# A change to a kernel

A Trainium2 kernel in Tile. Each change is traced through the code before it is run; then its result is given, and at the end why.

## The inputs

From the reference program:

~~~python
D_MODEL = 1024
BATCH = 1
SEQ = 1024
DEPTH = 1
DEC_BATCH = 1
DEC_SEQ = 1024
PAST_LEN = 128
GRID_W = 64
GLA_HEADS = 4
GLA_DK = 64
GLA_DV = 128
GLA_KEY = GLA_HEADS * GLA_DK
GLA_VAL = GLA_HEADS * GLA_DV
GLA_RANK = 16
GLA_TAU = 16.0
GLA_CHUNK = 64
POOL_GROUPS = 4
POOL_GC = 64
POOL_WIDTH = POOL_GROUPS * POOL_GC
POOL_WINDOWS = (2, 4, 8, 16)
NA_HEADS = 4
NA_HD = 64
NA_WIDTH = NA_HEADS * NA_HD
NA_WIN_R = 8
NA_WIN_C = 16
N_BRANCH = 3
D_FF = -(-8 * D_MODEL // (3 * 256)) * 256
DEEPNORM_ALPHA = (2 * DEPTH) ** 0.25
DEEPNORM_BETA = (8 * DEPTH) ** -0.25
LN_EPS = 1e-5
RMS_EPS = 1e-6
IN_SIZES = (GLA_KEY, GLA_KEY, GLA_VAL, GLA_VAL, 2 * GLA_RANK, POOL_WIDTH, 3 * NA_WIDTH, N_BRANCH * D_MODEL)
D_IN = sum(IN_SIZES)
IN_OFFSETS = [int(v) for v in np.cumsum(IN_SIZES)[:-1]]
kernel_name = 'hybrid_gla_pool_natten_encoder'
_first_inputs = setup_inputs
_narrow_inputs = setup_inputs
~~~

The reference program's inputs, by name, type and shape:

~~~text
x_prompt: float32 [1, 1024, 1024]
x_sample: float32 [1, 1024, 1024]
w_in: float32 [1, 1024, 5664]
gla_up_f: float32 [1, 16, 256]
gla_up_b: float32 [1, 16, 256]
gla_bias_f: float32 [1, 256]
gla_bias_b: float32 [1, 256]
gla_norm: float32 [1, 128]
pool_w: float32 [1, 4, 64, 64]
pool_scale: float32 [1, 256]
na_rpb: float32 [1, 4, 15, 31]
w_br_a: float32 [1, 512, 1024]
w_br_b: float32 [1, 256, 1024]
w_br_c: float32 [1, 256, 1024]
w_out: float32 [1, 1024, 1024]
ln1_g: float32 [1, 1024]
ln1_b: float32 [1, 1024]
w_gate: float32 [1, 1024, 2816]
w_up: float32 [1, 1024, 2816]
w_down: float32 [1, 2816, 1024]
ln2_g: float32 [1, 1024]
ln2_b: float32 [1, 1024]
~~~

## The kernel

This version passes the check below. Parts that the changes do not touch are left out, as marked.

~~~python
from collections import deque
import numpy as np
import concourse.bass as bass
import concourse.tile as tile
from concourse import mybir
F32 = mybir.dt.float32
F32R = mybir.dt.float32r
U32 = mybir.dt.uint32
AF = mybir.ActivationFunctionType
ALU = mybir.AluOpType
PSUM = bass.MemoryType.PSUM
DRAM = bass.MemoryType.DRAM
T = 1024
D = 1024
NK = 8
DFF = 2816
NF = DFF // 128
ALPHA = 2.0 ** 0.25
LN_EPS = 1e-5
# ... lines 20 to 29 stand in the diff
class Side:
    def __init__(self):
        self.q = deque()
        self.credit = 0.0
        self.rate = 0.0
    def attach(self, steps, over_us):
        self.q.extend(steps)
        self.rate = len(self.q) / max(over_us, 1e-6)
        self.credit = 0.0
    def tick(self, us):
        self.credit += us * self.rate
        while self.credit >= 1.0 and self.q:
            self.credit -= 1.0
            self.q.popleft()()
    def drain(self):
        while self.q:
            self.q.popleft()()
# ... lines 47 to 57 stand in the diff
    def bank(self, tag="m"):
# ... lines 59 to 106 stand in the diff
            j = 0
            c0 = c0 % 512
        else:
            i, j = k // u["per"], k % u["per"]
        return u["hi"][i][:, j, c0:c0 + n], u["lo"][i][:, j, c0:c0 + n]
    def chunk(self, us, fn, units=(), ahead=AHEAD):
        self.chunks.append(dict(us=us, fn=fn, units=list(units), ahead=ahead))
    def hook(self, fn):
        self.chunk(0.0, fn)
    def run(self):
        order = []
        t = 0.0
        seen = set()
        for c in self.chunks:
            c["t"] = t
# ... lines 122 to 131 stand in the diff
            c["fn"]()
# ... lines 133 to 145 stand in the diff
    def const_gla(self):
        nc, ins, ct, q = self.nc, self.ins, self.ct, self.nc.sync
        self.up = ct([128, 4, 128], "up", F32R)
        raw = self.page("upr")
        raw3 = raw.rearrange("p (h c) -> p h c", h=4)
        nc.vector.memset(raw, 0.0)
        self.zb = ct([128, 4], "zb")
        for i, n in enumerate("fb"):
            for r in range(3):
                q.dma_start(out=raw3[64 * i + 16 * r:64 * i + 16 * r + 16, :, 64 * i:64 * i + 64],
                            in_=ins["gla_up_" + n][0].rearrange("r (h d) -> r h d", h=4))
# ... lines 157 to 164 left out
        def fin():
            nc.scalar.copy(self.up, raw3)
            for p in (32, 96):
                sl = slice(p, p + 32)
                nc.vector.tensor_tensor(out=self.up[sl], in0=raw3[sl], in1=self.up[sl], op=ALU.subtract)
        return [fin]
    def const_gla2(self):
        nc, ins, ct, q = self.nc, self.ins, self.ct, self.nc.sync
# ... lines 173 to 183 left out
    def const_misc(self):
        nc, ins, ct, q = self.nc, self.ins, self.ct, self.nc.sync
# ... lines 186 to 203 left out
        nc, ins, ct, q = self.nc, self.ins, self.ct, self.nc.gpsimd
# ... lines 205 to 233 left out
            def f():
                b = self.bank("s")
                g = self.G[pr][hf][:, j0:j0 + 7, :]
                nc.tensor.matmul(b[:, 0:280], mt[:, 128:256], g.rearrange("p j c -> p (j c)"), start=True, stop=True)
                nc.vector.tensor_copy(g, b[:, 0:280].rearrange("p (j c) -> p j c", j=7))
                bc = lambda x: x.rearrange("p (o c) -> p o c", o=1).to_broadcast([128, 7, 40])
                nc.vector.copy_predicated(g, bc(outm[:, 40 * hf:40 * hf + 40]), bc(mt[:, 0:40]))
            return f
        return [mask] + [fin(pr, hf, j0) for pr in range(2) for hf in range(2) for j0 in (0, 7)]
    def xload(self, s, half, st, hs=(0, 1)):
# ... lines 244 to 264 left out
    def w_cols(self, name, c0, n, k0=0, nk=NK):
        return self.ins[name][0, k0 * 128:(k0 + nk) * 128, c0:c0 + n].rearrange("(k p) c -> p k c", p=128)
    def fm_product(self, b, u, xT, th, last=True):
        for k in range(NK):
            p = xT[k][th]
            self.mm3(b, self.w(u, k, 0, 128), (p.hi, p.lo), k == 0, k == NK - 1)
            if k == 3 or (last and k == 7):
                self.side.tick(12 * MM512)
    def fm_unit(self, S, c0, evac):
        u = self.unit(self.w_cols("w_in", c0, 128), [128, NK, 128])
        for th in range(2):
            def f(th=th):
                b = self.bank("m")
                self.fm_product(b, u, S.xT, th, False)
                evac(b, th)
                self.side.tick(12 * MM512)
            self.chunk(24 * MM512, f, [u])
    def tm_block(self, S, c0, evac):
        us = [self.unit(self.w_cols("w_in", c0, 256, 4 * i, 4), [128, 4, 256]) for i in range(2)]
        def part(tp):
# ... lines 285 to 295 left out
        for tp in range(4):
            self.chunk(24 * MM512, part(tp), us)
    def cv_lr(self, S):
        nc = self.nc
        S.lrT = [None, None]
        S.cv = self.dram.tile([T, 256], F32, tag="cv", name="cv")
        banks = {}
        ks = ((0, 3), (3, 3), (6, 2))
        for hf in range(2):
            if hf:
# ... lines 306 to 314 stand in the diff
                            if i == 0:
                                banks[t] = self.bank("m")
                            for kk in range(n):
                                k = k0 + kk
                                self.mm3(banks[t][:, 0:288], self.xt(S, k, t), self.w(u, kk, 0, 288), k == 0, k == NK - 1)
                            if i == 2:
                                self.cv_evac(S, banks.pop(t), t)
                        self.side.tick(2 * n * 3 * 0.123)
                    self.chunk(2 * n * 3 * 0.123, f, [u], 2.5)
    def cv_evac(self, S, b, t):
# ... lines 325 to 330 left out
        src = b[:, 256:288].rearrange("p (d r) -> p d r", d=2)
# ... lines 332 to 340 left out
        if t % 4 == 3:
            lrp = S.lrp
            def step():
                b2 = self.bank("s")
                for i in range(4):
                    sl = slice(i * 128, i * 128 + 128)
# ... lines 347 to 358 left out
        st = {}
# ... lines 360 to 441 left out
        def f(b, tp):
            p = self.page("v")
            self.nc.scalar.copy(p, b)
            S.v[pr].append(p)
# ... lines 446 to 448 left out
        def f(b, tp):
            t = self.page("ogt")
            nc.scalar.activation(t, b, AF.Tanh, scale=0.5)
            nc.vector.scalar_tensor_tensor(out=t, in0=t, scalar=1.0, in1=b, op0=ALU.add, op1=ALU.mult)
            t4 = t.rearrange("p (i c) -> p i c", c=128)
            g = self.gn.rearrange("p (o c) -> p o c", o=1).to_broadcast([128, 4, 128])
            nc.gpsimd.tensor_tensor(out=t4, in0=t4, in1=g, op=ALU.mult)
            S.og[pr].append(t)
# ... lines 457 to 460 left out
        st = {}
# ... lines 462 to 465 left out
            def f():
                b = self.bank("s")
                for j in range(4 * b_, 4 * b_ + 4):
                    nc.tensor.transpose(b[:, (j % 4) * 128:(j % 4) * 128 + 128], blk(S.k[h], j), self.ident)
                p = self.page("kt")
                nc.scalar.copy(p, b)
                st.setdefault("kt", []).append(p)
# ... lines 473 to 554 left out
        S.ya = [[None, None] for _ in range(4)]
        steps = []
# ... lines 557 to 586 left out
        steps = []
        S.yb = [[None, None] for _ in range(2)]
# ... lines 589 to 632 left out
        def f(b, th):
            p = self.page("cq")
            self.nc.scalar.activation(p, b, AF.Copy, scale=-0.125)
            S.cq[pr].append(p)
        return f
    def ck_evac(self, S, pr):
        def f(b, th):
            hi, lo = self.page("ckh", F32R), self.page("ckl", F32R)
            self.split_psum(b, hi, lo)
            S.ck[pr].append(Pair(hi, lo))
# ... lines 643 to 645 left out
        S.cvh = []
# ... lines 647 to 653 left out
        st = {}
        S.yc[pr] = [None, None]
# ... lines 656 to 754 left out
            def f():
                if g < 16:
                    score(g)
                    if g + 2 < 16:
                        prep(g + 2)
                if 0 <= g - 2 < 16:
                    transp(g - 2)
                if 0 <= g - 3 < 16:
                    pv(g - 3)
            return f
        return load, [lambda: (prep(0), prep(1))] + [step(g) for g in range(19)]
    def gate_branch(self, S, br, wname, nk, get_y, first, last):
        nc = self.nc
        per = 512 // (nk * 128)
        ub = None
        for f_ in range(NK):
            if f_ % per == 0:
                ub = self.unit(self.w_cols(wname, f_ * 128, 128 * per, 0, nk), [128, nk, 128 * per])
            ug = self.unit(self.w_cols("w_in", O_GATE + br * D + f_ * 128, 128), [128, NK, 128])
            for th in range(2):
                def f(f_=f_, th=th, ub=ub, ug=ug):
# ... lines 776 to 781 left out
                    ys = get_y()
# ... lines 783 to 792 left out
                    if last:
                        hi, lo = self.page("mh", F32R), self.page("ml", F32R)
                        nc.scalar.activation(hi, m, AF.Copy, scale=0.5)
                        nc.vector.scalar_tensor_tensor(out=lo, in0=m, scalar=0.5, in1=hi, op0=ALU.mult, op1=ALU.subtract)
                        S.m[f_][th] = Pair(hi, lo)
                        if f_ == NK - 1:
                            for k in range(NK):
                                S.xT[k][th] = None
                    if f_ == NK - 1 and th == 1:
                        ys.clear()
                self.chunk((24 + 3 * nk) * MM512, f, [ub, ug])
# ... lines 804 to 853 stand in the diff
            pgs = []
            for h in range(2):
                p = self.page("lnb")
                self.nc.gpsimd.dma_start(out=p, in_=self.ins[name + v][0:1, h * 512:(h + 1) * 512].to_broadcast([128, 512]))
                pgs.append(p)
            S.ln.append(pgs)
    def ln_stats(self, S, t, h):
        nc = self.nc
        if h == 0:
            S.bst[t] = self.tiny([128, 2, 6], "bst")
        nc.vector.bn_stats(out=S.bst[t][:, h, :], in_=S.acc[t][h])
        if h == 0:
            return
        mv = self.tiny([128, 3], "mv")
        nc.vector.bn_aggr(out=mv[:, 0:2], in_=S.bst.pop(t))
        nc.gpsimd.tensor_scalar(out=mv[:, 2:3], in0=mv[:, 1:2], scalar1=LN_EPS, scalar2=None, op0=ALU.add)
        nc.gpsimd.tensor_tensor(out=mv[:, 2:3], in0=mv[:, 2:3], in1=self.mhalf[:, 0:1], op=ALU.pow)
        S.mv[t] = mv
    def ln_norm(self, pgs, mv):
        for p in pgs:
            self.nc.vector.tensor_scalar(out=p, in0=p, scalar1=mv[:, 0:1], scalar2=mv[:, 2:3], op0=ALU.subtract, op1=ALU.mult)
    def ln1_step(self, S, t, ts):
        if t in ts:
            for h in range(2):
# ... lines 878 to 884 stand in the diff
            src = S.acc[4 * th + i][k // 4][:, (k % 4) * 128:(k % 4) * 128 + 128]
# ... lines 886 to 979 stand in the diff
            self.nc.vector.scalar_tensor_tensor(out=p, in0=p, scalar=S.mv[t][:, 0:1], in1=S.ln[0][h],
                                                op0=ALU.subtract, op1=ALU.mult)
    def ln2_norm(self, S, t, last):
        nc, mv = self.nc, S.mv[t]
        nc.vector.scalar_tensor_tensor(out=mv[:, 0:1], in0=mv[:, 0:1], scalar=-1.0, in1=mv[:, 2:3], op0=ALU.mult, op1=ALU.mult)
        for p in S.acc[t][1 if last else 0:]:
            nc.scalar.activation(p, p, AF.Identity, scale=mv[:, 2:3], bias=mv[:, 0:1])
    def ln2_out(self, S, s, t, last):
        nc = self.nc
        mv = S.mv.pop(t)
# ... lines 990 to 998 left out
        S.acc[t] = None
    def build(self):
        side, n = self.side, len(self.xs)
        Ss = [State() for _ in range(n)]
        for s, S in enumerate(Ss):
            self.sequence(Ss, s)
        self.run()
        side.drain()
    def start(self, S):
        nc = self.nc
        self.ident = self.ct([128, 128], "ident")
# ... lines 1010 to 1020 stand in the diff
        self.advance(0.5)
        for f in first[3:]:
            f()
        gate = self.tiny([128, 1], "gate", 1)
        nc.gpsimd.tensor_copy(gate, st[7, 1][:, 0:1])
        self.early = self.const_gla()
        self.more = self.const_na() + self.const_gla2()
        self.side.attach(self.xt_steps(S, 1, st), 11.0)
    def sequence(self, Ss, s):
        S, n, side, hook = Ss[s], len(self.xs), self.side, self.hook
        first, last = s == 0, s == n - 1
# ... lines 1032 to 1035 left out
        def after_cv():
            side.drain()
            steps = [f for z in zip(self.z_steps(S, 0), self.z_steps(S, 1)) for f in z]
            steps = [lambda: None] * 2 + steps
            if first:
                steps = self.early + steps + self.more
# ... lines 1042 to 1049 left out
        def na0():
            side.drain()
# ... lines 1052 to 1058 left out
        def na1():
            side.drain()
# ... lines 1061 to 1076 left out
        def g0():
            side.drain()
            side.attach(gla(0) + self.pool_steps(S) + [f for z in zip(self.z_steps(S, 2), self.z_steps(S, 3)) for f in z], 100.0)
        hook(g0)
        self.gate_branch(S, 2, "w_br_c", 2, lambda: S.yc, True, False)
        hook(side.drain)
# ... lines 1083 to 1085 left out
        self.tm_block(S, O_OG + 256, self.og_evac(S, 1))
        hook(lambda: side.attach(gla(1) + self.gla_y_steps(S), 98.0))
        self.gate_branch(S, 1, "w_br_b", 2, lambda: S.yb, False, False)
        hook(side.drain)
# ... lines 1090 to 1095 stand in the diff
            if not last:
                self.xload(s + 1, 0, st)
# ... lines 1098 to 1131 stand in the diff
        self.lr_steps = []
        self.c2, self.eq, self.ek = {}, {}, {}
        self.q = [[] for _ in range(4)]
        self.k = [[] for _ in range(4)]
        self.v = [[], []]
        self.og = [[], []]
        self.ya_tok = [[] for _ in range(4)]
        self.pseg = [None, None]
        self.cq = [[], []]
        self.ck = [[], []]
        self.yc = [None, None]
        self.m = [[None, None] for _ in range(NK)]
# ... lines 1144 to 1153 stand in the diff
    w2 = np.ones((128, 128), np.float32) + ident
    lt = (i[:, None] < i[None, :]).astype(np.float32)
    rev = -((i[:, None] // 32 == i[None, :] // 32) & (i[:, None] % 32 + i[None, :] % 32 == 31)).astype(np.float32)
    kc = np.arange(40)[None, :]
    outside = np.zeros((128, 80), np.float32)
    for hf in range(2):
        c0 = np.clip(32 * hf + i % 32 - 8, 0, 48)[:, None] - 24 * hf
        outside[:, 40 * hf:40 * hf + 40] = (kc < c0) | (kc >= c0 + 16)
    rc = np.zeros((128, 2, 16), np.float32)
    for g, w in enumerate((2, 4, 8, 16)):
        t = np.concatenate([np.arange(8), np.arange(T - 8, T)])
# ... lines 1165 to 1170 left out
def kernel(**inputs):
# ... lines 1172 to 1182 left out
    ys = [nc.dram_tensor(f"out_{i}", (1, T, D), _mybir.dt.float32, kind="ExternalOutput").ap() for i in range(2)]
# ... lines 1184 to 1187 left out
~~~

## The check

Each version is built for the chip and then run in the instruction-level simulator with its race detector on. The run must end, and the outputs must be finite and agree with the reference within bounds. A version can fail by a data race, a semaphore race, a deadlock, NaN or inf, wrong values, a read of memory that it has not written, or a refusal by the build. The simulator fills memory that was never written with NaN and refuses most reads of bytes that still belong to an earlier tile. Tile gives a tile its slot at its first write; tiles of one tag take their slots in the order in which the code first writes them, while other ready work may be reordered; a deadlock over slots is found when the kernel is built. The race detector takes semaphore waits and drains, with what follows from them, as order. Queue order serves between TensorE's matmuls and transposes, except in the row-tile case below; on another engine it does not order a compute instruction's write after an earlier compute instruction's read, whatever the distance. It also counts as data races, when nothing orders them, two engines on one PSUM bank and 32-partition quadrant, reads included; two matmuls from different row tiles of one tiling mode into one bank and quadrant; and two Pool instructions in which different Q7 cores both read or both write the same 16 partitions, the cores being counted from each operand's start partition. A wait on an engine's compute instruction covers its earlier compute instructions. Most reads of SBUF or PSUM bytes last written under another tensor's name are refused, padding included.

## Change 1, to the kernel above

~~~diff
--- before.py
+++ after.py
@@ -20,10 +20,12 @@
 RMS_EPS = 1e-6
 O_Q, O_K, O_V, O_OG, O_LR, O_PIN, O_CQ, O_CK, O_CV, O_GATE = 0, 256, 512, 1024, 1536, 1568, 1824, 2080, 2336, 2592
 BIG = 1e30
-MM512 = 0.216
-NPAGES = 88
-NRAW = 3
+MM512 = 0.227
+NPAGES = 94
+NRAW = 7
+NP = NF // 2
 AHEAD = 0.5
+PREP = 7.0
 class Pair:
     def __init__(self, hi, lo):
         self.hi, self.lo = hi, lo
@@ -47,11 +49,14 @@
 class Kernel:
     def __init__(self, tc, ins, xs, ys, pools):
         self.tc, self.nc, self.ins, self.xs, self.ys = tc, tc.nc, ins, xs, ys
-        self.const, self.pgp, self.rawp, self.small, self.ps, self.dram = pools
+        self.const, self.pgp, self.small, self.ps, self.dram = pools
         self.side = Side()
         self.order = []
+        self.raws = []
         self.n_dma = 0
+        self.n_prep = 0
         self.n_split = 0
+        self.n_done = 0
         self.chunks = []
     def page(self, name, dt=F32):
         return self.pgp.tile([128, 512], dt, tag="pg", name=name)
@@ -59,48 +64,80 @@
         return self.ps.tile([128, 512], F32, tag=tag, name="ps_" + tag)
     def tiny(self, shape, name, bufs=4):
         return self.small.tile(shape, F32, tag=name, name=name, bufs=bufs)
-    def mm3(self, out, a, b, start, stop):
+    def mm3(self, out, a, b, start, stop, **kw):
         mm = self.nc.tensor.matmul
-        mm(out, a[0], b[0], start=start, stop=False)
-        mm(out, a[0], b[1], start=False, stop=False)
-        mm(out, a[1], b[0], start=False, stop=stop)
+        mm(out, a[0], b[0], start=start, stop=False, **kw)
+        mm(out, a[0], b[1], start=False, stop=False, **kw)
+        mm(out, a[1], b[0], start=False, stop=stop, **kw)
     def split_psum(self, ps, hi, lo):
         self.nc.scalar.copy(hi, ps)
         self.nc.vector.tensor_tensor(out=lo, in0=ps, in1=hi, op=ALU.subtract)
     def unit(self, src, shape):
-        u = dict(src=src, shape=shape)
-        return u
-    def dma_unit(self, u):
-        _, a, b = u["shape"]
-        raw = self.rawp.tile([128, a, b], F32, tag="raw", name="raw")
-        if u.get("multi"):
-            for src, c0, n in u["src"]:
-                self.nc.sync.dma_start(out=raw[:, :, c0:c0 + n], in_=src)
-        else:
-            self.nc.sync.dma_start(out=raw, in_=u["src"])
-        u["raw"] = raw
-    def split_unit(self, u):
-        nc = self.nc
-        _, a, b = u["shape"]
+        _, a, b = shape
         per = max(1, 512 // b)
-        raw = u.pop("raw")
-        his, los = [], []
-        a0 = 0
-        while a0 < a:
+        raws = []
+        for a0 in range(0, a, per):
             n = min(per, a - a0)
             for b0 in range(0, b, 512):
                 w = min(512, b - b0)
-                hi = self.page("wh", F32R)
-                lo = self.page("wl", F32R)
-                hv = hi[:, 0:n * w].rearrange("p (a b) -> p a b", a=n)
-                lv = lo[:, 0:n * w].rearrange("p (a b) -> p a b", a=n)
-                rv = raw[:, a0:a0 + n, b0:b0 + w]
-                nc.scalar.copy(hv, rv)
-                nc.vector.tensor_tensor(out=lv, in0=rv, in1=hv, op=ALU.subtract)
-                his.append(hv)
-                los.append(lv)
-            a0 += n
-        u["hi"], u["lo"], u["per"], u["nb"] = his, los, per, (b + 511) // 512
+                if isinstance(src, list):
+                    part = [(x[:, a0:a0 + n, :], c0, c) for x, c0, c in src]
+                else:
+                    part = [(src[:, a0:a0 + n, b0:b0 + w], 0, w)]
+                raws.append(dict(src=part, n=n, w=w))
+        return dict(raws=raws, per=per, nb=(b + 511) // 512)
+    def quartet_units(self, src):
+        blocks = {}
+        for k, j in ((1, 1), (2, 1), (1, 2), (2, 2)):
+            ap = src(k, j)
+            n, w = ap.shape[1], ap.shape[2]
+            blocks[k, j] = dict(src=[(ap, 0, w)], n=n, w=w)
+        q = dict(blocks=blocks, tmp={})
+        use = {1: ((1, 1),), 2: ((2, 1),), 6: ((1, 1), (1, 2), (2, 2)), 5: (), 7: ((1, 2), (2, 2)), 4: ((2, 1),), 3: ((2, 2),)}
+        return {i: dict(raws=[blocks[x] for x in use[i]], q=q, i=i) for i in use}
+    def dma_raw(self, r):
+        raw = self.page("raw")[:, 0:r["n"] * r["w"]].rearrange("p (a b) -> p a b", a=r["n"])
+        for src, c0, n in r["src"]:
+            self.nc.sync.dma_start(out=raw[:, :, c0:c0 + n], in_=src)
+        r["raw"] = raw
+    def split(self, src, shape=None):
+        hi, lo = self.page("wh", F32R), self.page("wl", F32R)
+        if shape is not None:
+            n = shape * src.shape[2]
+            hi, lo = (x[:, 0:n].rearrange("p (a b) -> p a b", a=shape) for x in (hi, lo))
+        self.nc.scalar.copy(hi, src)
+        self.nc.vector.tensor_tensor(out=lo, in0=src, in1=hi, op=ALU.subtract)
+        return hi, lo
+    def prepare(self, u):
+        if "q" not in u:
+            return
+        q, i = u["q"], u["i"]
+        B = lambda k, j: q["blocks"][k, j]["raw"]
+        tmp, a = q["tmp"], q["blocks"][1, 1]["n"]
+        def comb(name, x, y):
+            p = self.page("wt").rearrange("p (a b) -> p a b", a=a)
+            self.nc.gpsimd.tensor_tensor(out=p, in0=x, in1=y, op=ALU.subtract)
+            tmp[name] = p
+            return p
+        if i == 6:
+            comb(6, B(2, 2), comb(5, B(1, 2), B(1, 1)))
+        elif i == 7:
+            comb(7, B(2, 2), B(1, 2))
+        elif i == 4:
+            comb(4, B(2, 1), tmp[6])
+        elif i != 5:
+            tmp[i] = B(*{1: (1, 1), 2: (2, 1), 3: (2, 2)}[i])
+    def split_unit(self, u):
+        if "q" in u:
+            q = u["q"]
+            src = q["tmp"][u["i"]]
+            u["op"] = self.split(src, q["blocks"][1, 1]["n"])
+            return
+        u["hi"], u["lo"] = [], []
+        for r in u["raws"]:
+            hi, lo = self.split(r.pop("raw"), r["n"])
+            u["hi"].append(hi)
+            u["lo"].append(lo)
     def w(self, u, k, c0, n):
         if u["nb"] > 1:
             i = k * u["nb"] + c0 // 512
@@ -122,10 +159,20 @@
             for u in c["units"]:
                 if id(u) not in seen:
                     seen.add(id(u))
-                    u["t"] = t
+                    u["t"] = t - u.get("lead", 0.0)
                     order.append(u)
             t += c["us"]
+        order.sort(key=lambda u: u["t"])
         self.order = order
+        known = {}
+        for u in order:
+            for r in u["raws"]:
+                if id(r) not in known:
+                    known[id(r)] = len(self.raws)
+                    r["users"] = 0
+                    self.raws.append(r)
+                r["users"] += 1
+            u["need"] = 1 + max([known[id(r)] for r in u["raws"]], default=-1)
         for c in self.chunks:
             if c["us"]:
                 self.advance(c["t"] + c["us"] + c["ahead"])
@@ -133,13 +180,33 @@
     def advance(self, upto):
         order = self.order
         while self.n_split < len(order) and order[self.n_split]["t"] <= upto:
-            self.fetch(self.n_split + 1)
-            self.split_unit(order[self.n_split])
+            u = order[self.n_split]
+            self.advance_prep(self.n_split + 1)
+            self.split_unit(u)
             self.n_split += 1
-        self.fetch(min(len(order), self.n_split + NRAW))
+            for r in u["raws"]:
+                r["users"] -= 1
+            while self.n_done < self.n_dma and not self.raws[self.n_done]["users"]:
+                self.n_done += 1
+        n = self.n_split
+        while n < len(order) and order[n]["t"] <= upto + PREP:
+            n += 1
+        self.advance_prep(n)
+        self.fetch(min(len(self.raws), self.n_done + NRAW))
+    def advance_prep(self, n):
+        while self.n_prep < n:
+            u = self.order[self.n_prep]
+            if "q" in u:
+                self.fetch(u["need"])
+                self.prepare(u)
+            elif self.n_prep == self.n_split:
+                self.fetch(u["need"])
+            else:
+                break
+            self.n_prep += 1
     def fetch(self, n):
         while self.n_dma < n:
-            self.dma_unit(self.order[self.n_dma])
+            self.dma_raw(self.raws[self.n_dma])
             self.n_dma += 1
     def ct(self, shape, name, dt=F32):
         return self.const.tile(shape, dt, tag=name, name=name)
@@ -306,9 +373,8 @@
                 self.hook(self.side.drain)
             for i, (k0, n) in enumerate(ks):
                 src = self.ins["w_in"][0, k0 * 128:(k0 + n) * 128, :]
-                u = dict(src=[(src[:, O_CV:O_CV + 256].rearrange("(k p) c -> p k c", p=128), 0, 256),
-                              (src[:, O_LR:O_LR + 32].rearrange("(k p) c -> p k c", p=128), 256, 32)],
-                         shape=[128, n, 288], multi=True)
+                u = self.unit([(src[:, O_CV:O_CV + 256].rearrange("(k p) c -> p k c", p=128), 0, 256),
+                               (src[:, O_LR:O_LR + 32].rearrange("(k p) c -> p k c", p=128), 256, 32)], [128, n, 288])
                 for j in range(2):
                     def f(i=i, j=j, k0=k0, n=n, u=u, hf=hf):
                         for t in (4 * hf + 2 * j, 4 * hf + 2 * j + 1):
@@ -804,50 +870,43 @@
     def wout(self, S, s):
         nc = self.nc
         S.acc = [[None, None] for _ in range(8)]
-        S.x1T = [[None, None] for _ in range(NK)]
-        S.st1 = {}
+        S.x1f = {}
+        S.xop = {i: [None] * 4 for i in range(1, 8)}
+        S.x1d = self.dram.tile([T, D], F32, tag="x1d", name="x1d")
+        S.x1e = self.dram.tile([T, D], F32, tag="x1e", name="x1e")
         banks = {}
         self.hook(lambda: self.ln_bcast(S, "ln1"))
-        for th in range(2):
-            for ch in range(2):
-                for i in range(4):
-                    src = self.ins["w_out"][0, i * 256:(i + 1) * 256, ch * 512:(ch + 1) * 512].rearrange("(k p) c -> p k c", p=128)
-                    u = self.unit(src, [128, 2, 512])
-                    def f(th=th, ch=ch, i=i, u=u):
-                        for tt in range(4):
-                            t = 4 * th + tt
-                            if i == 0:
-                                banks[tt] = self.bank("m")
-                                if ch == 0:
-                                    S.acc[t] = []
-                                p = self.page("acc")
-                                nc.sync.dma_start(out=p, in_=self.xs[s][0, t * 128:(t + 1) * 128, ch * 512:(ch + 1) * 512])
-                                S.acc[t].append(p)
-                            for kk in range(2):
-                                k = 2 * i + kk
-                                mp = S.m[k][th]
-                                sl = slice(tt * 128, tt * 128 + 128)
-                                self.mm3(banks[tt], (mp.hi[:, sl], mp.lo[:, sl]), self.w(u, kk, 0, 512), k == 0, k == NK - 1)
-                            if tt % 2 == 1:
-                                self.side.tick(12 * MM512)
-                            if i == 3:
-                                a = S.acc[t][ch]
-                                nc.vector.scalar_tensor_tensor(out=a, in0=a, scalar=ALPHA, in1=banks.pop(tt), op0=ALU.mult, op1=ALU.add)
-                        if i == 3 and ch == 1:
-                            for k in range(NK):
-                                S.m[k][th] = None
-                            nop = lambda: None
-                            ts = range(4 * th, 4 * th + 4)
-                            steps = [lambda t=t: self.ln1_step(S, t, ts) for t in range(4 * th, 4 * th + 5)]
-                            steps += [nop] if th == 0 else []
-                            trs = [lambda k=k: self.x1_transpose(S, k, th) for k in range(NK)]
-                            res = [lambda t=t: self.ln1_res(S, t) for t in ts]
-                            if th == 0:
-                                self.side.attach(steps + trs + res, 41.0)
-                            else:
-                                self.side.attach(steps, 7.0)
-                                self.late = [nop] * 4 + trs + res
-                    self.chunk(24 * MM512, f, [u])
+        for ch in range(2):
+            us = []
+            for i in range(4):
+                src = self.ins["w_out"][0, i * 256:(i + 1) * 256, ch * 512:(ch + 1) * 512].rearrange("(k p) c -> p k c", p=128)
+                us.append(self.unit(src, [128, 2, 512]))
+                us[-1]["lead"] = (0.5 if ch else 0.1) * (3 - i) * 24 * MM512
+            for t in range(8):
+                def f(ch=ch, t=t, us=us):
+                    th, tt = t // 4, t % 4
+                    b = self.bank("m")
+                    if ch == 0:
+                        S.acc[t] = []
+                    a = self.page("acc")
+                    nc.sync.dma_start(out=a, in_=self.xs[s][0, t * 128:(t + 1) * 128, ch * 512:(ch + 1) * 512])
+                    S.acc[t].append(a)
+                    sl = slice(tt * 128, tt * 128 + 128)
+                    for k in range(NK):
+                        mp = S.m[k][th]
+                        self.mm3(b, (mp.hi[:, sl], mp.lo[:, sl]), self.w(us[k // 2], k % 2, 0, 512), k == 0, k == NK - 1)
+                        if k % 2 == 1:
+                            self.side.tick(6 * MM512)
+                    nc.vector.scalar_tensor_tensor(out=a, in0=a, scalar=ALPHA, in1=b, op0=ALU.mult, op1=ALU.add)
+                    self.ln_stats(S, t, ch)
+                    if ch == 1 and t:
+                        self.ln_norm(S.acc[t - 1], S.mv.pop(t - 1))
+                    if ch == 1 and t == 4:
+                        self.side.attach([lambda k=k: self.x1_first(S, k) for k in range(NK)], 19.0)
+                    if ch == 1 and t == 7:
+                        self.ln_norm(S.acc[t], S.mv.pop(t))
+                        self.side.attach([lambda: None] * 2 + self.x1_second(S) + [lambda: self.ln1_spill(S)], 20.0)
+                self.chunk(24 * MM512, f, us, 2.0)
     def ln_bcast(self, S, name):
         S.ln = []
         for v in ("_g", "_b"):
@@ -878,7 +937,7 @@
                 self.ln_stats(S, t, h)
         if t - 1 in ts:
             self.ln_norm(S.acc[t - 1], S.mv.pop(t - 1))
-    def x1_transpose(self, S, k, th):
+    def x1_page(self, S, k, th):
         nc = self.nc
         b = self.bank("s")
         for i in range(4):
@@ -886,94 +945,282 @@
             nc.tensor.transpose(b[:, i * 128:i * 128 + 128], src, self.ident)
         x = self.page("x1f")
         nc.scalar.activation(x, b, AF.Identity, scale=self.g1[:, k:k + 1], bias=self.b1[:, k:k + 1])
+        S.x1f[k, th] = x
+        return x
+    def x1_operand(self, S, i, k, src):
         hi, lo = self.page("x1h", F32R), self.page("x1l", F32R)
-        nc.scalar.copy(hi, x)
-        nc.vector.tensor_tensor(out=lo, in0=x, in1=hi, op=ALU.subtract)
-        S.x1T[k][th] = Pair(hi, lo)
-    def ln1_res(self, S, t):
-        nc = self.nc
-        for h in range(2):
+        self.nc.scalar.copy(hi, src)
+        self.nc.vector.tensor_tensor(out=lo, in0=src, in1=hi, op=ALU.subtract)
+        S.xop[i][k] = (hi, lo)
+    def x1_first(self, S, k):
+        self.x1_operand(S, 1 + k // 4, k % 4, self.x1_page(S, k, 0))
+    def x1_second(self, S):
+        f, tmp = S.x1f, {}
+        def comb(e, x, y, op):
+            p = self.page("x1s")
+            e.tensor_tensor(out=p, in0=x, in1=y, op=op)
+            return p
+        def s2(k):
+            def g():
+                a21, a22 = self.x1_page(S, k, 1), self.x1_page(S, k + 4, 1)
+                tmp[1, k] = comb(self.nc.vector, a21, a22, ALU.add)
+            return g
+        def s2b(k):
+            def g():
+                tmp[2, k] = comb(self.nc.vector, tmp[1, k], f[k, 0], ALU.subtract)
+                self.x1_operand(S, 6, k, tmp[2, k])
+            return g
+        def s1(k):
+            def g():
+                tmp[3, k] = comb(self.nc.vector, f.pop((k, 0)), f.pop((k, 1)), ALU.subtract)
+                self.x1_operand(S, 5, k, tmp.pop((1, k)))
+            return g
+        def s3(k):
+            def g():
+                self.x1_operand(S, 7, k, tmp.pop((3, k)))
+                tmp[4, k] = comb(self.nc.gpsimd, f.pop((k + 4, 0)), tmp.pop((2, k)), ALU.subtract)
+            return g
+        def s4(k):
+            def g():
+                self.x1_operand(S, 4, k, f.pop((k + 4, 1)))
+                self.x1_operand(S, 3, k, tmp.pop((4, k)))
+            return g
+        r = range(4)
+        first = [g for z in zip([s2(k) for k in r] + [lambda: None], [lambda: None] + [s2b(k) for k in r]) for g in z]
+        return first + [s1(k) for k in r] + [s3(k) for k in r] + [s4(k) for k in r]
+    def ln1_spill(self, S):
+        for t in range(8):
+            for h in range(2):
+                self.nc.sync.dma_start(out=S.x1d[t * 128:(t + 1) * 128, h * 512:(h + 1) * 512], in_=S.acc[t][h])
+            S.acc[t] = None
+    def ln1_res(self, S, t, h):
+        nc = self.nc
+        at = lambda d: d[t * 128:(t + 1) * 128, h * 512:(h + 1) * 512]
+        st = {}
+        def load():
+            st["p"] = self.page("res")
+            nc.sync.dma_start(out=st["p"], in_=at(S.x1d))
+        def scale():
+            p = st["p"]
+            nc.gpsimd.tensor_tensor(out=p, in0=p, in1=S.ln[0][h], op=ALU.mult)
+            nc.gpsimd.tensor_tensor(out=p, in0=p, in1=S.ln[1][h], op=ALU.add)
+        def store():
+            nc.sync.dma_start(out=at(S.x1e), in_=st.pop("p"))
+        return [load, scale, store]
+    USE = (1, 2, 6, 5, 7, 4, 3)
+    def product_order(self, n, first=1):
+        out = []
+        def emit(*x):
+            if x not in out and x[0] < n:
+                out.append(x)
+        for q in range(first):
+            emit(q, 1)
+            emit(q, 2)
+        for q in range(n):
+            if q == n - 1 and first == 1:
+                for i in (1, 5, 6, 2, 7, 3, 4):
+                    emit(q, i)
+                break
+            for i in (1, 2, 6, 5, 7):
+                emit(q, i)
+            emit(q + 1, 6 if (q + 1, 1) in out else 1)
+            emit(q, 4)
+            emit(q, 3)
+        return out
+    def strassen_banks(self, Q, i, tag="m"):
+        name = {1: "X", 6: "X", 7: "X", 4: "X", 2: "Z", 5: "W", 3: "W"}[i]
+        start = i in (1, 2, 5)
+        if start:
+            Q[name] = self.bank(tag)
+        return Q[name], start
+    def copy_out(self, b, name):
+        p = self.page(name)
+        self.nc.scalar.copy(p, b)
+        return p
+    def gate_up(self, S, at_end):
+        nc = self.nc
+        qs = []
+        for p in range(NP):
+            for n in ("w_gate", "w_up"):
+                src = lambda k, j: self.w_cols(n, (2 * p + j - 1) * 128, 128, 4 * k - 4, 4)
+                qs.append(dict(p=p, gate=n == "w_gate", ops=self.quartet_units(src)))
+        S.ad = [self.dram.tile([128, 4, 14, 128], F32, tag=f"a{p}", name=f"a{p}") for p in range(NP)]
+        si = {}
+        def out(Q, c, src):
+            if Q["gate"]:
+                p = src if src is not Q.get("X") else self.page("si")
+                nc.scalar.activation(p, src, AF.Silu)
+                si[Q["p"], c] = p
+            else:
+                p = si[Q["p"], c]
+                nc.vector.tensor_tensor(out=p, in0=p, in1=src, op=ALU.mult)
+        def add(page, b):
+            nc.vector.tensor_tensor(out=page, in0=page, in1=b, op=ALU.add)
+            return page
+        def product(n, Q, i):
+            def f():
+                b, start = self.strassen_banks(Q, i, "s" if n == 3 and i == 1 else "m")
+                wh, wl = Q["ops"][i]["op"]
+                for k in range(4):
+                    self.mm3(b, (wh[:, k, :], wl[:, k, :]), S.xop[i][k], start and k == 0, k == 3, skip_group_check=True)
+                    if k == 1:
+                        self.side.tick(6 * MM512)
+                Q["ops"][i].pop("op")
+                if i == 1:
+                    Q["s1"] = self.copy_out(b, "s1")
+                elif i == 2:
+                    out(Q, 11, add(Q.pop("s1"), Q.pop("Z")))
+                elif i == 6:
+                    Q["u2"] = self.copy_out(b, "u2")
+                elif i == 7:
+                    u3 = self.copy_out(b, "u3")
+                    out(Q, 22, add(u3, Q["W"]))
+                elif i == 4:
+                    out(Q, 21, Q["X"])
+                    Q.pop("X")
+                elif i == 3:
+                    out(Q, 12, add(Q.pop("u2"), Q.pop("W")))
+                    if not Q["gate"]:
+                        p = Q["p"]
+                        steps = self.a_steps(S, p, {c: si.pop((p, c)) for c in (11, 12, 21, 22)})
+                        if p < 8:
+                            r = [self.ln1_res(S, p, h) for h in range(2)]
+                            steps += [r[0][0], r[1][0], r[0][1], r[1][1], r[0][2], r[1][2]]
+                        self.side.attach(steps, 30.0)
+                self.side.tick(6 * MM512)
+            return f
+        for j, (n, i) in enumerate(self.product_order(2 * NP, 4)):
+            if j == 8:
+                self.hook(self.side.drain)
+            if (n, i) == (2 * NP - 1, 6):
+                self.hook(at_end)
+            self.chunk(12 * MM512, product(n, qs[n], i), [qs[n]["ops"][i]], 5.0)
+    def a_steps(self, S, p, a):
+        nc = self.nc
+        tmp = {}
+        def comb(x, y, op):
+            t = self.page("as")
+            nc.vector.tensor_tensor(out=t, in0=x, in1=y, op=op)
+            return t
+        def operand(i):
+            def f():
+                if i == 1:
+                    src = a[11]
+                elif i == 2:
+                    src = a[12]
+                elif i == 6:
+                    tmp[1] = comb(a[21], a[22], ALU.add)
+                    src = tmp[2] = comb(tmp[1], a[11], ALU.subtract)
+                elif i == 5:
+                    src = tmp.pop(1)
+                elif i == 7:
+                    src = comb(a.pop(11), a.pop(21), ALU.subtract)
+                elif i == 4:
+                    src = a.pop(22)
+                else:
+                    src = comb(a.pop(12), tmp.pop(2), ALU.subtract)
+                tmp["o", i] = self.split(src)
+            return f
+        def store(i):
+            def f():
+                o = 2 * self.USE.index(i)
+                for j, x in enumerate(tmp.pop(("o", i))):
+                    nc.sync.dma_start(out=S.ad[p][:, :, o + j, :], in_=x.bitcast(F32).rearrange("p (t c) -> p t c", t=4))
+            return f
+        nop = lambda: None
+        return [g for z in zip([operand(i) for i in self.USE] + [nop], [nop] + [store(i) for i in self.USE]) for g in z]
+    def down(self, S, s, last, before_last, on_tail, finish):
+        nc = self.nc
+        def row(p):
+            w = self.ins["w_down"][0]
+            return lambda k, j: w[(2 * p + k - 1) * 128:(2 * p + k) * 128, (j - 1) * 512:j * 512].rearrange("p (o c) -> p o c", o=1)
+        parts = [[0]] + [[i, i + 1] for i in range(1, NP, 2)]
+        qs = []
+        before = MM512 * 21 * 4
+        for part in parts:
+            ops = [self.quartet_units(row(p)) for p in part]
+            for j, i in enumerate(self.USE):
+                for o in ops:
+                    o[i]["lead"] = before * 0.95 * (7 - j) / 7
+            before = MM512 * 21 * 4 * len(part)
+            for t in range(4):
+                qs.append(dict(part=part, t=t, ops=ops, first=part is parts[0], last=part is parts[-1], end=t == 3))
+        def load(Q):
+            def f():
+                if Q["first"]:
+                    for t in (Q["t"], Q["t"] + 4):
+                        S.acc[t] = [self.page("acc") for _ in range(2)]
+                        for h in range(2):
+                            nc.sync.dma_start(out=S.acc[t][h], in_=S.x1e[t * 128:(t + 1) * 128, h * 512:(h + 1) * 512])
+                Q["a"] = []
+                for p in Q["part"]:
+                    pgs = []
+                    for g in range(4):
+                        n = 4 if g < 3 else 2
+                        pg = self.page("a", F32R)[:, 0:n * 128].rearrange("p (o c) -> p o c", o=n)
+                        nc.sync.dma_start(out=pg.bitcast(F32), in_=S.ad[p][:, Q["t"], 4 * g:4 * g + n, :])
+                        pgs.append(pg)
+                    Q["a"].append(pgs)
+            return f
+        def late(f=None):
+            if pend:
+                pend.popleft()()
+            if f is not None:
+                pend.append(f)
+        pend = deque()
+        def add(Q, t, h, b, e=None):
             a = S.acc[t][h]
-            nc.gpsimd.tensor_tensor(out=a, in0=a, in1=S.ln[0][h], op=ALU.mult)
-            nc.gpsimd.tensor_tensor(out=a, in0=a, in1=S.ln[1][h], op=ALU.add)
-    def ffn(self, S, s, before_last, on_tail, finish):
-        nc = self.nc
-        parts = [[2 * p, 2 * p + 1] for p in range(NF // 2 - 2)] + [list(range(NF - 4, NF))]
-        S.a = {}
-        prev = None
-        first = [True] * 16
-        def gu(f_, th, ug, uu):
+            if Q["first"] and e is None:
+                nc.vector.scalar_tensor_tensor(out=a, in0=a, scalar=ALPHA, in1=b, op0=ALU.mult, op1=ALU.add)
+            else:
+                (e or nc.vector).tensor_tensor(out=a, in0=a, in1=b, op=ALU.add)
+        def product(Q, i):
             def f():
-                bg = self.bank("m")
-                bu = self.bank("m")
-                for b, u in ((bg, ug), (bu, uu)):
-                    self.fm_product(b, u, S.x1T, th, b is bg)
-                    if b is bg:
-                        x = self.page("si")
-                        nc.scalar.activation(x, bg, AF.Silu)
-                nc.vector.tensor_tensor(out=x, in0=x, in1=bu, op=ALU.mult)
-                hi, lo = self.page("ah", F32R), self.page("al", F32R)
-                nc.scalar.copy(hi, x)
-                nc.vector.tensor_tensor(out=lo, in0=x, in1=hi, op=ALU.subtract)
-                S.a[f_, th] = Pair(hi, lo)
-                self.side.tick(12 * MM512)
-                if f_ == NF - 1:
-                    for k in range(NK):
-                        S.x1T[k][th] = None
-            return f
-        def down_group(part, uds, t, c):
-            def f():
-                b = self.bank("s")
-                n = len(part)
-                for i, f_ in enumerate(part):
-                    p = S.a[f_, t // 4]
-                    sl = slice((t % 4) * 128, (t % 4) * 128 + 128)
-                    self.mm3(b, (p.hi[:, sl], p.lo[:, sl]), self.w(uds[i], 0, c * 512, 512), i == 0, i == n - 1)
-                a = S.acc[t][c]
-                i = 2 * t + c
-                if first[i]:
-                    first[i] = False
-                    nc.vector.scalar_tensor_tensor(out=a, in0=a, scalar=ALPHA, in1=b, op0=ALU.mult, op1=ALU.add)
-                else:
-                    nc.vector.tensor_tensor(out=a, in0=a, in1=b, op=ALU.add)
-                if c == 1 and t % 4 == 3:
-                    for f_ in part:
-                        S.a.pop((f_, t // 4))
+                n = len(Q["part"])
+                b, start = self.strassen_banks(Q, i)
+                o = 2 * self.USE.index(i)
+                for j in range(n):
+                    pg = Q["a"][j][o // 4]
+                    self.mm3(b, (pg[:, o % 4, :], pg[:, o % 4 + 1, :]), [x[:, 0, :] for x in Q["ops"][j][i]["op"]],
+                             start and j == 0, j == n - 1, skip_group_check=True)
+                t = Q["t"]
+                if i == 1:
+                    Q["s1"] = self.copy_out(b, "s1")
+                elif i == 2:
+                    add(Q, t, 0, Q.pop("Z"))
+                    add(Q, t, 0, Q.pop("s1"), nc.vector)
+                elif i == 6:
+                    Q["u2"] = self.copy_out(b, "u2")
+                elif i == 5:
+                    add(Q, t + 4, 1, Q["W"])
+                elif i == 7:
+                    u3 = self.copy_out(b, "u3")
+                    late(lambda: add(Q, t + 4, 1, u3, nc.vector))
+                elif i == 4:
+                    late()
+                    add(Q, t + 4, 0, Q.pop("X"))
+                    if Q["last"]:
+                        finish(t + 4)
+                elif i == 3:
+                    late()
+                    add(Q, t, 1, Q.pop("W"))
+                    add(Q, t, 1, Q.pop("u2"), nc.vector if Q["last"] else nc.gpsimd)
+                    if Q["last"]:
+                        finish(t)
                 self.side.tick(3 * n * MM512)
             return f
-        for pi, part in enumerate(parts):
-            groups = []
-            if prev is not None:
-                groups = [down_group(prev[0], prev[1], t, c) for t in range(8) for c in range(2)]
-            us = [[self.unit(self.w_cols(n, f_ * 128, 128), [128, NK, 128]) for n in ("w_gate", "w_up")] for f_ in part]
-            todo = [(fi, th) for fi in range(len(part)) for th in range(2)]
-            if pi == 0:
-                todo.sort(key=lambda x: x[1])
-            gi = 0
-            for i, (fi, th) in enumerate(todo):
-                if pi == 0 and i == 1:
-                    self.hook(lambda: (self.side.drain(), self.side.attach(self.late, 10.0)))
-                if pi == 0 and i == 2:
-                    self.hook(self.side.drain)
-                if pi == len(parts) - 1 and i == len(todo) - 1:
-                    self.hook(before_last)
-                self.chunk(48 * MM512, gu(part[fi], th, *us[fi]), us[fi])
-                n = min(len(groups), len(groups) * (i + 1) // 4)
-                while gi < n:
-                    self.chunk(3 * len(prev[0]) * MM512, groups[gi], prev[1])
-                    gi += 1
-            uds = [self.unit(self.ins["w_down"][0, f_ * 128:(f_ + 1) * 128, :].rearrange("p (o c) -> p o c", o=1), [128, 1, 1024])
-                   for f_ in part]
-            prev = (part, uds)
-        part, uds = prev
-        self.hook(on_tail)
-        for t in range(8):
-            for c in range(2):
-                g = down_group(part, uds, t, c)
-                def f(g=g, t=t, c=c):
-                    g()
-                    finish(t, c)
-                self.chunk(3 * len(part) * MM512, f, uds, 2.5)
+        yield load(qs[0])
+        loaded = 1
+        for n, i in self.product_order(len(qs)):
+            Q = qs[n]
+            while loaded < len(qs) and loaded <= n + 1:
+                self.hook(load(qs[loaded]))
+                loaded += 1
+            if Q["last"] and i == 1 and Q["t"] == 0:
+                self.hook(before_last)
+            if Q["last"] and i == 5 and Q["end"]:
+                self.hook(on_tail)
+            self.chunk(3 * len(Q["part"]) * MM512, product(Q, i), [o[i] for o in Q["ops"]], 2.0)
     def ln2_pre(self, S, t):
         for h in (0, 1) if t == 7 else (0,):
             p = S.acc[t][h]
@@ -1010,11 +1257,11 @@
         nc.scalar.dma_start(out=self.ident, in_=self.ins["c_ident"])
         st = {}
         self.xload(0, 0, st, (0,))
-        self.fetch(1)
+        self.fetch(2)
         self.xload(0, 0, st, (1,))
-        self.fetch(2)
+        self.fetch(4)
         self.xload(0, 1, st)
-        self.fetch(3)
+        self.fetch(NRAW)
         first = self.xt_steps(S, 0, st)
         for f in first[0:3]:
             f()
@@ -1090,6 +1337,7 @@
         self.gate_branch(S, 0, "w_br_a", 4, lambda: S.ya, False, True)
         self.wout(S, s)
         st, post = {}, []
+        order = [0, 4, 1, 5, 2, 6, 3, 7]
         def before_last():
             side.drain()
             self.ln_bcast(S, "ln2")
@@ -1098,34 +1346,37 @@
         def on_tail():
             if not last:
                 self.xload(s + 1, 1, st)
-                side.attach(self.xt_steps(Ss[s + 1], 0, st) + self.xt_steps(Ss[s + 1], 1, st), 36.0)
-        def finish(t, c):
-            self.ln_stats(S, t, c)
-            if c == 1:
-                if 0 < t < 7:
-                    self.ln2_norm(S, t - 1, last)
-                if 1 < t < 7:
-                    self.ln2_out(S, s, t - 2, last)
-                if t == 7:
-                    post.extend([lambda: (self.ln2_norm(S, 6, last), self.ln2_out(S, s, 5, last)),
-                                 lambda: (self.ln2_norm(S, 7, last), self.ln2_out(S, s, 6, last)),
-                                 lambda: self.ln2_out(S, s, 7, last)])
-        def finish_last(t, c):
-            if c == 0 and t:
-                self.ln2_norm(S, t - 1, last)
-            if c == 1 and t == 7:
-                self.ln2_out(S, s, t - 1, last)
-            self.ln_stats(S, t, c)
-            if c == 1:
-                self.ln2_pre(S, t)
-                if 0 < t < 7:
-                    self.ln2_out(S, s, t - 1, last)
-                if t == 7:
-                    self.ln2_out(S, s, t, last)
-        self.ffn(S, s, before_last, on_tail, finish_last if last else finish)
+                side.attach(self.xt_steps(Ss[s + 1], 0, st), 9.0)
+        def finish(t):
+            if t > 3:
+                return
+            def stats(t):
+                self.ln_stats(S, t, 0)
+                self.ln_stats(S, t, 1)
+                if last:
+                    self.ln2_pre(S, t)
+            steps = [lambda: stats(t), lambda: stats(t + 4),
+                     lambda: self.ln2_norm(S, t, last), lambda: self.ln2_norm(S, t + 4, last),
+                     lambda: self.ln2_out(S, s, t, last), lambda: self.ln2_out(S, s, t + 4, last)]
+            if t < 3:
+                side.attach(steps, 9.0)
+            else:
+                post.extend(steps)
+        def finish_last(t):
+            if t not in (3, 7):
+                finish(t)
+                return
+            self.ln_stats(S, t, 0)
+            self.ln_stats(S, t, 1)
+            self.ln2_pre(S, t)
+            self.ln2_norm(S, t, last)
+            self.ln2_out(S, s, t, last)
+        down = self.down(S, s, last, before_last, on_tail, finish_last if last else finish)
+        self.gate_up(S, next(down))
+        list(down)
         hook(side.drain)
         if not last:
-            hook(lambda: side.attach(post, 8.0))
+            hook(lambda: side.attach(post + self.xt_steps(Ss[s + 1], 1, st), 20.0))
 class State:
     def __init__(self):
         self.xT = [[None, None] for _ in range(NK)]
@@ -1144,10 +1395,10 @@
         self.mv, self.bst = {}, {}
 def encoder_kernel(tc, ins, xs, ys):
     with tc.tile_pool(name="const", bufs=1) as const, tc.tile_pool(name="pg", bufs=NPAGES) as pgp, \
-            tc.tile_pool(name="raw", bufs=NRAW) as rawp, tc.tile_pool(name="small", bufs=4) as small, \
+            tc.tile_pool(name="small", bufs=4) as small, \
             tc.tile_pool(name="ps", bufs=4, space=PSUM) as ps, tc.tile_pool(name="dr", bufs=2, space=DRAM) as dram:
         with tc.manual_schedule():
-            Kernel(tc, ins, xs, ys, (const, pgp, rawp, small, ps, dram)).build()
+            Kernel(tc, ins, xs, ys, (const, pgp, small, ps, dram)).build()
 def shape_constants():
     i = np.arange(128)
     ident = np.eye(128, dtype=np.float32)
~~~

### Trace

1. Inventory, in diff order.
 - Constants: `NPAGES` 94, `NRAW` 7, `PREP` 7.0; the raw pool is dropped and raws become `pg` pages.
 - `mm3` takes keywords; `unit` now lists raws; `quartet_units`, `dma_raw`, `split` and `prepare` are new (temporaries `wt`, subtracted on Pool).
 - `run`, `advance`, `advance_prep`: units sorted by time with a `lead`; raws counted by users.
 - `cv_lr`: the two-source unit goes through `unit`.
 - `wout`: loops `ch` outside, `t` from 0 to 7 inside; `ln_stats(S, t, ch)` runs per chunk; touches tags `pg`, `m`, `bst`, `mv`.
 - `x1_*`, `ln1_spill`, `ln1_res`: seven operand sets, DRAM `x1d` and `x1e`.
 - `gate_up`, `a_steps`, `down`: seven-product block multiplication, banks X, Z, W, DRAM `a0` to `a10`.
 - `start`, `sequence`, `encoder_kernel`: fetch counts, new finish order, pool tuple without raw.

2. Space. The old `pg` took 88 x 2 KiB = 176 KiB. The old raw slots were at most 4 KiB each ([128, 8, 128] F32), three of them: 12 KiB, together 188 KiB. The new `pg` takes 94 x 2 KiB = 188 KiB. There is no growth.

3. Algebra. With `b` accumulating in X: product 1 gives P1 (copied to `s1`), 6 gives U2 (copied), 7 gives U3 (copied), 4 adds A22(B21 - T2). W holds P5, in `gate_up` read at 7 for C22, then 3 adds S4 B22 for C12. `comb(6, B(2, 2), comb(5, B(1, 2), B(1, 1)))` is T2 = B22 - (B12 - B11); `comb(7, ...)` is B22 - B12. On the other side S1 = A21 + A22, S2 = S1 - A11, S3 = A11 - A21, S4 = A12 - S2. All four outputs come out right, with the signs consistent.

4. Accumulation flags. `start and k == 0` is true only for 1, 2 and 5, each on a fresh bank, so one first matmul clears each bank's bits. The Trainium skill's PSUM page says such a first matmul clears the whole bank's bits and later ones without it add; X, Z and W are separate one-bank tiles. Nothing here clears another group.

5. Bank count in `gate_up`, first trips. (0,1) X0, (0,2) Z0, (1,1) X1, (1,2) Z1, (2,1) X2, (2,2) Z2; (3,1) takes tag `s`. Each Z dies at its add. At (0,5) the `m` tiles are X0, X1, X2, W0: four of four. (0,4) and (0,3) end X0 and W0 before W1 is needed. No overflow.

6. Are the operands ready at (0,2)? `x1_first` gets 8 steps over 19 us; three chunks of 5.448 us give 6.9 credits, so six steps run. Two remain, ahead of two empty steps, 22 steps and the spill: 27 over 20 us. During (0,1), 2.724 us gives 3 steps, so k = 6 and 7 are traced before (0,2). The hook at `j == 8` drains the rest before (0,6).

7. Small tags in `wout`. `ln_stats` is unchanged: `if h == 0: S.bst[t] = self.tiny([128, 2, 6], "bst")`, then `bn_stats(out=S.bst[t][:, h, :], ...)`; only for h = 1 does `bn_aggr(..., in_=S.bst.pop(t))` read it. `tiny(self, shape, name, bufs=4)` gives tag `bst` four slots. How many are live at once?
 - Before: `ln1_step` called both halves of one t together, so one `bst` tile was opened and closed per t.
 - Now: ch = 0, t = 0 first-writes `bst[0]` half 0 (slot 1); t = 1, 2, 3 take slots 2 to 4.
 - ch = 0, t = 4: `bn_stats` into `bst[4]` is the fifth first write of the tag. The remaining accesses of `bst[0]` are half 1 and `bn_aggr`, in ch = 1, t = 0, four chunks later in the code.
 - ch = 0, t = 7 would make eight live tiles; ch = 1, t = 7 is the last close.
 So the fifth `bn_stats` needs a slot whose release comes only after Vector instructions that the code issues later.

8. Can the later work overtake it? The kernel is traced under `tc.manual_schedule()`, and the blocked `bn_stats` is on Vector. Behind it on that engine stand the `scalar_tensor_tensor` of t = 5 and on, which read and so release the `m` banks, and then the `bn_stats` and `bn_aggr` of ch = 1. With Vector held at t = 4, banks m fill, TensorE stops, and `bn_aggr` for t = 0 is never reached. Only reordering within Vector could pass the blocked write. The printed lines give no other release: nothing between t = 4 and ch = 1 touches `bst[0]`, and the default `bufs` is not overridden.

9. `mv` under the same test: it is allocated only at h = 1 and popped by `ln_norm` one chunk later, two live. That closes. In `finish`, `stats(t)` calls both halves in succession, so `bst` there is also at most one open at a time.

10. `pg` is tight as well. At (3,1): 16 `acc`, 4 `lnb`, 40 operand pages, 8 operand sources, 2 `si`, 6 split pages, 9 raws and 5 temporaries come to 90. `s1` and three `s4` steps push the code-order count to about 95 or 96 against 94. TensorE may run (3,2) and (0,6) ahead, releasing four pages, and the spill's DMAs need no page, so this overflow has an outlet that step 7 lacks.

11. `down`. `Q["first"] and e is None` scales each accumulator exactly once: (t,0) at 2, (t+4,1) at 5, (t+4,0) at 4, (t,1) at 3. `x1e` is written for p < 8, all attached before the load at (21,6); `S.ad[p]` stores precede their loads by whole parts. In the last quartet, order 1, 5, 6, 2, 7, 3, 4 still pops the pending U3 add before `finish(7)`. Pool's new subtracts work in SBUF, which the Trainium skill's GPSIMD page requires since it has no PSUM access.

12. Weighing. The arithmetic, banks and DRAM order hold. The fault met first is in `wout`: eight `bst` tiles stay open across the `ch` loop where the tag has four slots, and the fifth waits on aggregates issued behind it. The forecast is a slot deadlock found when the kernel is built; the residual doubt is whether the builder moves the later Vector work past the blocked write.

Verdict before the run: it deadlocks (chance of passing: 10 in 100).

### Result

The version deadlocked.

~~~text
DeadlockException: Deadlock detected!
Tile bst_6712 (needed by I-6713, InstBNStats from kernel.py::923) is waiting for a slot of tag 'bst' (without tag= or offset=, a tile's tag is its name) of pool 'small' (bufs=4); all of that tag's slots are held by bst_6592, bst_6622, bst_6652, bst_6682.
If the tiles on a line above must be live at the same time, raise bufs= for their tag or give some of them another tag.
  line 1435, in kernel: with _tile.TileContext(nc) as tc:
~~~

## Trying a fix

Step 7 already finds the fault. `bst_6712`, needed by `I-6713` for `t = 4`, is the fifth tile; `bst_6592`, `bst_6622`, `bst_6652` and `bst_6682` belong to `t = 0` to `3`. The `ch` loop keeps eight tiles open, so tag `bst` must supply eight slots.

~~~diff
--- before.py
+++ after.py
@@ -920,5 +920,5 @@
         nc = self.nc
         if h == 0:
-            S.bst[t] = self.tiny([128, 2, 6], "bst")
+            S.bst[t] = self.tiny([128, 2, 6], "bst", 8)
         nc.vector.bn_stats(out=S.bst[t][:, h, :], in_=S.acc[t][h])
         if h == 0:
~~~

Eight slots let every `t` keep its first-half statistics until its second half, where `bn_aggr` closes them; `stats(t)` and `mv` need no more. Four extra tiles of 48 bytes cost 192 bytes per partition before padding, at most 256 with it, which should fit. The larger risk is hidden behind this fault: the `pg` count of step 10 comes to about 95 or 96 against 94, and may deadlock next. Chance of passing: 66 in 100.

The patched version gave wrong values.

~~~text
output 0 (1, 1024, 1024): relative error 4.057e-06 (under 2e-2 is asked for); farthest at (0, 890, 300): -7.727766036987305 for -7.727472305297852
output 1 (1, 1024, 1024): relative error 1.851e-01 (under 2e-2 is asked for); farthest at (0, 952, 991): 8.462650299072266 for 37.94465637207031
~~~

### A second try, on top of the first

The run shows that the slot deadlock is gone and that another fault, hidden by it, now shows. Output 0 agrees; output 1 is farthest off at row 952, column 991, which is `t = 7`, `h = 1` of the last sequence. The first test in `ln2_pre` is `for h in (0, 1) if t == 7 else (0,)`, so for `t = 7` both halves already hold `(p - mean) * g`. The new `finish_last` then calls `ln2_norm`, which for `last` takes `S.acc[t][1:]` and applies `rstd` and `-mean * rstd` to that prepared half. The removed `finish_last` normalised `t - 1` only, thus at most `t = 6`, and went from `ln2_pre` to `ln2_out` for 7. Likely `ln2_out`, whose lines are left out, still expects this. A repair can skip `ln2_norm` for 7 and keep it for 3.

~~~diff
--- before.py
+++ after.py
@@ -1370,5 +1370,6 @@
             self.ln_stats(S, t, 1)
             self.ln2_pre(S, t)
-            self.ln2_norm(S, t, last)
+            if t != 7:
+                self.ln2_norm(S, t, last)
             self.ln2_out(S, s, t, last)
         down = self.down(S, s, last, before_last, on_tail, finish_last if last else finish)
~~~

With the guard, `t = 7` reaches `ln2_out` as before the change, while `t = 3` keeps its normalised second half. Tiles 4, 5 and 6 go through `finish`, and output 0 never calls `ln2_pre`, so neither is affected. Dropping one small product and one activation adds no page, slot or engine pair. The remaining doubt is a second numerical fault under the same error of 0.185. Chance of passing: 91 in 100.

The patched version passed the check.

The run confirms that both patches together cure the faults: no slot deadlock, and both outputs agree in simulation, though the patched version was not run on a chip. It does not prove the reading of the left-out `ln2_out`, which the second try called likely; the agreeing values support it. The block products and the `wout` order stay. The price is four more `bst` slots; the `pg` deadlock that the first forecast feared did not appear.

## Why change 1 failed

The deciding rule, as many slots as tiles that must be live at once, is stated by the message. Before the change the same `ln_stats` lines were safe, because `ln1_step` ran both halves of one t together, and the removed `finish` and `finish_last` took the two halves of one t in successive calls.

The second fault has its own rule: each half page must have the mean taken off and `rstd` applied exactly once. `ln2_pre` and `ln2_norm` share the pages of a t between them. `ln2_pre` applies no `rstd`; that `ln2_out` does so for its pages is inferred, since the body of `ln2_out` is left out. For t = 0 to 6 of the last sequence `ln2_pre` takes page 0 and `ln2_norm` takes page 1, so they do not meet. For t = 7 `ln2_pre` takes both, and `ln2_norm` has none left. The removed `finish_last` kept to this by never calling `ln2_norm` for 7.

On a chip. The build stops while the instructions are being ordered, so no program exists and nothing reaches a chip.

The trace in hindsight. The forecast of a deadlock was right. Step 7 decided it with the correct count, and the message settles step 8's doubt: no work that frees a `bst` slot passed the blocked write.

Step 10's page count, "about 95 or 96 against 94", rests partly on what runs ahead. The patched version keeps `NPAGES = 94` and builds, so either the outlet that the step names was enough or the count was a little high; the run does not tell which.

Step 11 follows `finish(7)` for the order of the adds without testing the body of `finish_last`, and so missed the second normalisation of t = 7. Step 12's sentence that the arithmetic holds is therefore false: the block products are right, but the last layer norm of t = 7 is not. The first try missed it too, and named only the `pg` count as the larger risk. The first patched run then gave wrong values in output 1 alone, as a fault in a path taken only for the last sequence should.

To carry over. When a loop order is swapped so that a tile opened in one pass is closed only in the next, count how many tiles of its tag are open at the end of the first pass and compare that with the tag's `bufs`, default included. When two helpers share the halves of a tile by a special case on its index, check a rewritten caller at that index.
